# A change to a kernel

A Trainium2 kernel in raw Bass. Each change is traced through the code before it is run; then its result is given, and at the end why.

## The inputs

From the reference program:

~~~python
D_MODEL = 1024
BATCH = 1
SEQ = 256
DEPTH = 2
N_MIXERS = 2
N_MOBA = (DEPTH + 1) // 2
N_GDN = DEPTH // 2
MOBA_HEAD_DIM = 128
MOBA_HEADS = D_MODEL // MOBA_HEAD_DIM
MOBA_WIDTH = MOBA_HEADS * MOBA_HEAD_DIM
MOBA_BLOCK = 256
MOBA_TOP_K = 3
MOBA_Q_CHUNK = 64
MOBA_IN = 4 * MOBA_WIDTH
GDN_HEAD_DIM = 128
GDN_HEADS = D_MODEL // GDN_HEAD_DIM
GDN_WIDTH = GDN_HEADS * GDN_HEAD_DIM
GDN_CONV = 4
GDN_CHUNK = 64
GDN_IN = 4 * GDN_WIDTH + 2 * GDN_HEADS
DEEPNORM_ALPHA = (2.0 * DEPTH) ** 0.25
DEEPNORM_BETA = (8.0 * DEPTH) ** -0.25
LN_EPS = 1e-5
RMS_EPS = 1e-6
L2_EPS = 1e-6
ADA_INIT_SCALE = 0.1
NEG = -1e30
DEPTH_2 = 1
F32 = jnp.float32
EPS = 1e-6
MEM_LEN = 256
GRID_W = 64
CONV_W = 3
ML_HEADS = 4
ML_HEAD_DIM = 128
ML_WIDTH = ML_HEADS * ML_HEAD_DIM
ML_CHUNK = 64
NA_HEADS = 8
NA_HEAD_DIM = 64
NA_WIDTH = NA_HEADS * NA_HEAD_DIM
NA_WIN_ROWS_MAX = 8
NA_WIN_COLS = 16
XA_HEADS = 4
XA_HEAD_DIM = 128
XA_WIDTH = XA_HEADS * XA_HEAD_DIM
N_BRANCHES = 3
D_FF = 2816
def setup_inputs(seed=0):
    out = dict(first_inputs(seed))
    for name, value in second_inputs(seed + 1).items():
        if name != "x":
            out[name + "_2"] = value
    return out
def setup_inputs(seed=0):
    import zlib
    import numpy as np
    out = dict(_drawn_inputs(seed))
    spreads = {}
    factors = {'ln_g': 3.083,
     'gdn_norm_w': 25.836,
     'b_ml_igate_2': 64.0,
     'b_ml_conv_2': 21.582,
     'ml_norm_g_2': 19.131,
     'na_rpb_2': 28.637,
     'mem_norm_g_2': 8.0,
     'b_merge_gate_2': 8.0,
     'b_ffn_conv_2': 20.674,
     'ln_b': 4.091,
     'ffn_norm_g_2': 5.72}
    for name, (base, spread) in spreads.items():
        noise = np.random.default_rng([zlib.crc32(name.encode()), seed]).standard_normal(out[name].shape)
        drawn = base * np.exp(spread * noise) if base else spread * noise
        out[name] = __import__('jax').numpy.asarray(drawn.astype(out[name].dtype))
    for name, factor in factors.items():
        out[name] = (out[name] * factor).astype(out[name].dtype)
    return out
~~~

## The kernel

This version passes the check below. Parts that the changes do not touch are left out, as marked.

~~~python
from contextlib import ExitStack
import numpy as np
import concourse.bass as bass
from concourse import mybir
F32 = mybir.dt.float32
F32R = mybir.dt.float32r
ALU = mybir.AluOpType
ACT = mybir.ActivationFunctionType
X = mybir.AxisListType.X
P = 128
D = 1024
KT = D // P
S = 256
# ... lines 14 to 17 left out
EPS = 1e-6
FF = 2816
FT = FF // P
UNIT = 8
GROUP = 4
PAIR = 2
RAW = 4
ADA = 48
# ... lines 26 to 32 stand in the diff
    FIRST[_name] = _n
    _n += _count
UNITS = _n
LOADED = {n: 16 + f + (32 if f else 0) for n, f in FIRST.items()}
STRIDE = {n: 8 if n == "moba_in" else 4 for n in FIRST}
COUNT = dict(STAGES)
def place(name, n):
# ... lines 40 to 46 stand in the diff
for _name, _count in PARAMS:
    PCOL[_name] = _n
    _n += _count
NPARAM = _n
CONSTS = [("ident", P), ("fw", 3 * P), ("bw", 3 * P), ("neg", 3 * P), ("level", LEVELS * P), ("colmask", S),
          ("pick", 31)]
CCOL = {}
_n = 0
for _name, _count in CONSTS:
    CCOL[_name] = _n
    _n += _count
NCONST = _n
ML_ROWS = 36
def build(nc, io):
    ctx = ExitStack()
    with ctx:
        _program(nc, io, ctx)
def _program(nc, io, ctx):
# ... lines 65 to 74 stand in the diff
        ("_exp",): [("moba", 16), ("na", 16), ("xa", 8)],
        ("_high",): [("na", 8), ("xa", 4)],
        ("_turned", "_natural"): [("moba_v", 8), ("mem_v", 2), ("ml_v", 2), ("na_v", 2)],
        ("_hi", "_lo"): [(f"in{n}", KT) for n in range(6)] + [("in6m", 4), ("in7", KT), ("in8", KT), ("in9", FT)],
    }
    shared, start = {}, {}
    for kinds, order in turns.items():
        for kind in kinds:
            at = 0
            for tag, n in order:
                shared[tag + kind], start[tag + kind] = "turn" + kind, at
                at += n
    sems = {}
    def sem(name):
        name = shared.get(name, name)
        if name not in sems:
            sems[name] = ctx.enter_context(nc.semaphore(name))
        return sems[name]
    def after(name, n):
        return sem(name), n + start.get(name, 0)
    raw = sb("raw", [P, RAW, PAIR * UNIT * P])
    w_hi = sb("w_hi", [P, GROUP, UNIT * P], F32R)
    w_lo = sb("w_lo", [P, GROUP, UNIT * P], F32R)
    in_hi = sb("in_hi", [P, FT, S], F32R)
    in_lo = sb("in_lo", [P, FT, S], F32R)
    x_t = sb("x_t", [P, KT, S])
    proj = sb("proj", [P, 32, S])
# ... lines 102 to 107 left out
    stat = sb("stat", [P, 2, S])
# ... lines 109 to 113 left out
    small = sb("small", [P, 2, 16])
# ... lines 115 to 117 left out
    ps = ctx.enter_context(nc.psum_tensor("ps", [P, 8, 512], F32))
    def area(at, *shape, of=work):
        v = of[:, at:at + int(np.prod(shape))]
        return v.rearrange("p (a b) -> p a b", a=shape[0]) if len(shape) == 2 else v
    acc = area(0, 4, D)
    sq = area(0, KT, S)
    h_t = area(2048, KT, S)
    vnat = area(0, 2, D)
    lg = {n: [area(2048, 2, S), area(2560, 2, S)] for n in ("na", "xa")}
    pt = {n: area(3072, 2, S) for n in ("ml", "na", "xa")}
    bias = [area(4096, 2, S), area(4608, 2, S)]
    cin = [area((S + 3) * u, S + 3) for u in range(GROUP)]
    fbuf = [area(2048 + 512 * u, 2, S) for u in range(2)]
    eb = [area(2048, 4, S), area(1024, 4, S)]
    ml_vnat = area(0, 2, 4 * P)
    wsum = area(3584, 2, S)
    gsq = area(4096, 4, S)
    lsq = area(2048, 12, S)
    osq = [area(1024, 4, S), area(2048, 4, S)]
    ctm, pm, lt, aqk = ([area(1024 * n + 512 * p, 4, P) for p in range(2)] for n in range(4))
    dec, kb = area(4096, 4, P), area(4608, 2, S)
    kv_flat = memkv[:].rearrange("p a b -> p (a b)")
    vnat_flat = mem_vnat[:].rearrange("p a b -> p (a b)")
    moba_vnat = area(0, 2, D, of=kv_flat)
    lg["moba"] = [area(512 * n, 2, S, of=vnat_flat) for n in range(2)]
    pt["moba"] = area(4096, 2, S)
# ... lines 144 to 149 stand in the diff
    ident = consts[:, CCOL["ident"]:CCOL["ident"] + P]
    ones = consts[:, CCOL["fw"]:CCOL["fw"] + P]
    def pick(t, n):
        a = CCOL["pick"] + 15 - t
        return consts[:, a:a + n]
    def param(name, k=0, n=1, rows_=P):
        return params[0:rows_, PCOL[name] + k:PCOL[name] + k + n]
# ... lines 157 to 159 left out
    def half(bank, k):
        return ps[:, bank, k * S:(k + 1) * S]
    def flat(t):
        return t.rearrange("p a b -> p (a b)")
    loaded, hi_done, lo_done, unit_done, taken = (sem(n) for n in
        ("pair_loaded", "unit_hi", "unit_lo", "unit_multiplied", "bank_taken"))
    def all_taken(name, n=None):
        return GROUP + FIRST[name] + (COUNT[name] if n is None else n)
    block = ctx.enter_context(nc.Block())
    @block.sync
    def _(sp):
        sp.dma_start(params[:], io["params"]).then_inc(sem("params_in"), 16)
        early = CCOL["neg"]
        sp.dma_start(consts[:, 0:early], io["consts"][:, 0:early]).then_inc(sem("consts_in"), 16)
        sp.dma_start(x_t[:], io["x_t"]).then_inc(sem("x_in"), 16)
        def load(g, src, i=None):
            at = 0 if i is None else i
            if i is not None or g >= RAW:
                sp.wait_ge(lo_done, at * RAW * PAIR + PAIR * (g - RAW + 1))
            sp.dma_start(raw[:, g % RAW, :], src).then_inc(sem(f"slot_in{g % RAW}"), 16)
            if i is not None or g >= 2:
                sp.wait_ge(sem(f"slot_in{(g - 2) % RAW}"), at * 16 + 16 * ((g - 2) // RAW + 1))
                sp.sem_inc(loaded, 1)
        def load_stage(name, first, count):
            g = LOADED[name] // PAIR + first
            if count % RAW == 0 and g % RAW == 0 and count > RAW:
                with sp.Fori(0, count // RAW) as i:
                    for c in range(RAW):
                        load(g + c, io[name][bass.ds(i * RAW + (first + c), 1)].rearrange("a p n -> (a p) n"), i)
            else:
                for c in range(count):
                    load(g + c, io[name][first + c])
        for g in range(8):
            load(g, io["ada"][g])
        for start in (0, 4):
            with sp.Fori(start, start + 4) as i:
                for c in range(RAW):
                    src, first = (io["moba_in"], c) if c < 2 else (io["ada"], 6 + c)
                    load(8 + c, src[bass.ds(i * 2 + first, 1)].rearrange("a p n -> (a p) n"), i)
            if start == 0:
                sp.dma_start(consts[:, early:], io["consts"][:, early:]).then_inc(sem("masks_in"), 16)
# ... lines 201 to 218 stand in the diff
            for n, (w, a) in enumerate(((w_hi, in_hi), (w_hi, in_lo), (w_lo, in_hi))):
                for k in range(UNIT):
                    if tag and n < 2:
                        pe.wait_ge(*after(f"{tag}_{('hi', 'lo')[n]}", k + 1))
                    mm = pe.matmul(half(u, 0), w[:, u, k * P:(k + 1) * P], a[:, base + k, :],
                                   start=(n == 0 and k == 0), stop=(n == 2 and k == UNIT - 1))
            mm.then_inc(unit_done, 1)
        def project(name, tag, first_group=0, groups=None, base=0):
            first = FIRST[name]
            groups = COUNT[name] // GROUP if groups is None else groups
            with pe.Fori(first_group, first_group + groups) as i:
                for u in range(GROUP):
                    pe.wait_ge(lo_done, i * STRIDE[name] + (LOADED[name] + u + 1))
                    pe.wait_ge(taken, i * GROUP + (first + u + 1))
                    unit(u, tag if u == 0 else None, base)
        def project_short(name, tag, base=0, between={}):
            for n in range(COUNT[name]):
                pe.wait_ge(lo_done, LOADED[name] + n + 1)
                pe.wait_ge(taken, FIRST[name] + n + 1)
                unit(n % GROUP, tag if n == 0 else None, base)
                if n in between:
                    between[n]()
        def split_mm(out, u, blocks, start, stop):
            last = len(blocks) - 1
            for n, (w, a) in enumerate(((w_hi, in_hi), (w_hi, in_lo), (w_lo, in_hi))):
                for m, (b, k) in enumerate(blocks):
                    mm = pe.matmul(out, w[:, u, b * P:(b + 1) * P], a[:, k, :],
                                   start=start and n == 0 and m == 0, stop=stop and n == 2 and m == last)
            return mm
        def keep_warm(n, bank):
            for _ in range(n):
                pe.matmul(half(bank, 0), ident, consts[:, 0:S], start=True, stop=True)
# ... lines 251 to 265 left out
        def stream(name, n):
            pe.wait_ge(lo_done, place(name, n) + 1)
            pe.wait_ge(taken, FIRST[name] + n + 1)
# ... lines 269 to 313 left out
        pe.wait_ge(lo_done, 14)
        keep_warm(10, 6)
        pe.wait_ge(lo_done, 16)
# ... lines 317 to 320 left out
        pe.wait_ge(lo_done, place("moba_in", 12))
        add_partitions(range(0, 1), "mod_gate")
        pe.wait_ge(*after("mod_read", 1))
        def turn_v(t, bank):
            pe.wait_ge(taken, all_taken("moba_in", 25 + t))
# ... lines 326 to 339 left out
        pe.wait_ge(lo_done, LOADED["moba_out"])
# ... lines 341 to 343 left out
        def sum_total(bank, tag, name):
            pe.wait_ge(*after(f"{tag}_total", KT - 1))
            pe.matmul(half(bank, 0), ones, stat[:, 0, :], start=True, stop=True).then_inc(sem(name), 1)
# ... lines 347 to 377 left out
        for n in range(8):
            u = n % GROUP
            pe.wait_ge(lo_done, LOADED["gdn_in"] + 24 + n + 1)
            pe.wait_ge(taken, FIRST["gdn_in"] + 24 + n + 1)
# ... lines 382 to 386 left out
        pe.wait_ge(taken, all_taken("gdn_in"))
# ... lines 388 to 390 left out
        pe.wait_ge(taken, all_taken("gdn_in"))
# ... lines 392 to 496 left out
        pe.wait_ge(taken, all_taken("mem_kv"))
# ... lines 498 to 503 left out
        pe.wait_ge(taken, all_taken("w_in", 16))
# ... lines 505 to 554 left out
        pe.wait_ge(taken, all_taken("w_in", 28))
# ... lines 556 to 569 left out
        pe.wait_ge(taken, all_taken("w_in"))
# ... lines 571 to 575 left out
        first = FIRST["branch"]
        for i in range(3):
            for u in range(GROUP):
                n = first + GROUP * i + u
                pe.wait_ge(lo_done, LOADED["branch"] + GROUP * i + u + 1)
                pe.wait_ge(taken, n + 1)
                for t in range(2):
# ... lines 583 to 603 stand in the diff
        def link(ins):
            act_in[0] += 1
            ins.then_inc(sem("act_chain"), 1)
            act.wait_ge(*after("act_chain", act_in[0]))
        def high_part(r, u, i=None, stride=0):
            c = slice((r % PAIR) * UNIT * P, (r % PAIR + 1) * UNIT * P)
            if i is None:
                act.wait_ge(loaded, r // PAIR + 1)
# ... lines 612 to 616 left out
            act.copy(w_hi[:, u, :], src).then_inc(hi_done, 1)
        def high(name, n):
            if FIRST[name] + n >= GROUP:
                act.wait_ge(unit_done, FIRST[name] + n - GROUP + 1)
            high_part(place(name, n), n % GROUP)
        def project(name, evac, first_group=0, groups=None):
            first = FIRST[name]
            groups = COUNT[name] // GROUP if groups is None else groups
            with act.Fori(first_group, first_group + groups) as i:
                for u in range(GROUP):
                    act.wait_ge(unit_done, i * GROUP + (first + u + 1))
                    evac(i, u)
                    high_part(LOADED[name] + STRIDE[name] + u, u, i, STRIDE[name])
        def plain(dst):
            def evac(i, u):
                act.copy(dst[:, bass.ds(i * GROUP + u, 1), :], ps[:, u:u + 1, 0:S]).then_inc(taken, 1)
            return evac
        def split(tag, tiles, src, ready, ready_at, base=0):
            for k in range(tiles):
                act.wait_ge(*after(ready, ready_at(k)))
                act.copy(in_hi[:, base + k, :], src(k)).then_inc(sem(f"{tag}_hi"), 1)
        def square(tag, src, k):
            act.activation(sq[:, k, :], src[:, k, :], ACT.Square).then_inc(sem(f"{tag}_sq"), 1)
        def squares(tag, src, ready=None):
            for k in range(KT):
                if ready:
                    act.wait_ge(*after(ready, k + 1))
# ... lines 644 to 652 stand in the diff
        act.sem_inc(taken, GROUP)
        act.wait_ge(*after("params_in", 16))
        act.activation(cs[:], param("c", 0, 8), ACT.Silu).then_inc(sem("cs_ready"), 1)
        act.wait_ge(*after("cs_ready", 1))
        for n in range(GROUP):
            high("moba_in", n)
        split("in0", KT, lambda k: h_t[:, k, :], "h0", lambda k: k + 1)
        project("moba_in", plain(proj), groups=6)
        def copy_out(name, n, dst):
            act.wait_ge(unit_done, FIRST[name] + n + 1)
            act.copy(dst, half(n % GROUP, 0)).then_inc(taken, 1)
        def stream(name, n, dst):
            copy_out(name, n, dst)
            high(name, n + GROUP)
# ... lines 667 to 672 left out
        def attention(name, heads, finish, beside=None, round_next=None):
            for h in range(heads + 1):
                if h < heads:
                    act.wait_ge(*after(f"{name}_max", h + 1))
                    for qt in range(2):
                        act.activation(lg[name][h % 2][:, qt, :], lg[name][h % 2][:, qt, :], ACT.Exp,
                                       bias=small[:, 0, 4 * (h % 2) + qt:4 * (h % 2) + qt + 1],
                                       accum_out=small[:, 0, 4 * (h % 2) + 2 + qt:4 * (h % 2) + 3 + qt]
# ... lines 681 to 694 left out
        act.wait_ge(taken, all_taken("moba_in", 24))
# ... lines 696 to 715 left out
        def moba_finish(h):
            act.wait_ge(*after("moba_out", h + 1))
            act.copy(in_hi[:, 8 + h, :], gated[h % 2]).then_inc(sem("in1_hi"), 1)
# ... lines 719 to 725 left out
        for k in range(KT + 1):
            if k < KT:
                act.wait_ge(*after("ln0_scaled", k + 1))
                act.activation(h_t[:, k, :], sq[:, k, :], ACT.Identity, bias=ln_bias[:, 0, k:k + 1],
                               scale=mod[:, 1, 8 + k:9 + k]).then_inc(sem("h1"), 1)
            if k >= 1:
                act.wait_ge(*after("h1", k))
                act.copy(in_hi[:, k - 1, :], h_t[:, k - 1, :]).then_inc(sem("in2_hi"), 1)
        def evac_conv(i, u):
            act.wait_ge(*after("conv_free", i * GROUP + (u + 1)))
            act.copy(cin[u][:, 3:3 + S], ps[:, u, 0:S])
            act.activation(proj[:, bass.ds(i * GROUP + u, 1), :], ps[:, u:u + 1, 0:S], ACT.Copy,
                           scale=params[:, bass.ds(i * GROUP + (PCOL["gdn_conv"] + 72 + u), 1)]).then_inc(taken, 1)
# ... lines 739 to 746 left out
        act.activation(rows[0:8, 1, :], rows[0:8, 1, :], ACT.Ln, bias=1.0).then_inc(sem("gdn_ln"), 1)
        project("gdn_in", evac_conv, first_group=1, groups=5)
        for n in range(8):
            act.wait_ge(unit_done, FIRST["gdn_in"] + 24 + n + 1)
            act.copy(proj[:, 24 + n, :], half(n % GROUP, 0)).then_inc(taken, 1)
# ... lines 752 to 760 left out
        act.wait_ge(taken, all_taken("gdn_in"))
# ... lines 762 to 766 left out
        for sg in range(2):
            for p in range(2):
# ... lines 769 to 780 left out
                for m in range(2):
                    h = 2 * g + m
                    for c in range(2):
                        j = 2 * m + c
                        act.activation(kdg[p][:, j, :], ps[:, 2, j * P:(j + 1) * P], ACT.Copy,
                                       scale=gexp[:, c, h:h + 1]).then_inc(sem("gdn_kdg"), 1)
# ... lines 787 to 813 left out
        for n in range(KT):
# ... lines 815 to 817 left out
            if n in (4, 5):
                for k in range(4 * (n - 4), 4 * (n - 3)):
                    act.wait_ge(*after("mem_h", k + 1))
                    act.copy(in_hi[:, 8 + k, :], h_t[:, k, :]).then_inc(sem("in4_hi"), 1)
        squares("ln1", x_t, "ln1_centred")
        for n in range(KT):
            act.wait_ge(unit_done, FIRST["mem_kv"] + n + 1)
            act.copy(memkv[:, n, :], half(n % GROUP, 0)).then_inc(taken, 1)
# ... lines 826 to 838 left out
            if n in (5, 6):
                for k in range(4 * (n - 5), 4 * (n - 4)):
                    act.wait_ge(*after("mix_h", k + 1))
                    act.copy(in_hi[:, k, :], h_t[:, k, :]).then_inc(sem("in5_hi"), 1)
# ... lines 843 to 847 left out
        act.activation(rows[:, 2, :], rows[:, 2, :], ACT.Ln, bias=1.0).then_inc(sem("ml_ln"), 1)
        project("w_in", plain(proj), first_group=1, groups=3)
        act.wait_ge(taken, all_taken("w_in", 16))
# ... lines 851 to 866 left out
        for h in range(4):
# ... lines 868 to 878 left out
            act.activation(gsq[:, h, :], half(7, 0), ACT.Square).then_inc(sem("ml_hsq"), 1)
# ... lines 880 to 885 left out
        def high_of(name, base, h, rows_):
# ... lines 887 to 889 left out
            act.copy(in_hi[p0:p0 + rows_, base + t, :], ps[p0:p0 + rows_, 7, 0:S]).then_inc(sem(f"{name}_high"), 1)
        def gate(n):
            act.wait_ge(unit_done, FIRST["merge"] + n + 1)
            act.activation(proj[:, n, :], half(n % GROUP, 0), ACT.Identity, bias=param("merge_b", n)).then_inc(taken, 1)
            if n % 2:
                high("merge", n + GROUP)
        act.wait_ge(*after("in6m_lo", 4))
        attention("na", 8, lambda h: high_of("na", 12, h, 64), beside=gate,
                  round_next=lambda n: high("merge", n + GROUP))
        attention("xa", 4, lambda h: high_of("xa", 16, h, P), beside=lambda n: gate(16 + n),
                  round_next=lambda n: high("merge", 16 + n + GROUP))
        act.wait_ge(taken, all_taken("merge"))
        for b in range(3):
            act.activation(proj[:, 8 * b:8 * b + 8, :], proj[:, 8 * b:8 * b + 8, :], ACT.Sigmoid).then_inc(sem("gates"), 1)
        act.wait_ge(taken, all_taken("merge"))
        for n in range(COUNT["branch"]):
            high("branch", n + GROUP)
        split("in7", KT, lambda k: h_t[:, k, :], "merged", lambda k: 9 + k // 2)
        root_table()
        for n in range(KT):
# ... lines 910 to 916 stand in the diff
            for m in range(2):
                act.wait_ge(unit_done, i * GROUP + (first + 2 * m + 1))
                act.wait_ge(*after("ffn_pair_free", i * 2 + (2 * base + m + 1)))
                act.copy(cin[m][:, 1:1 + S], ps[:, 2 * m, 0:S]).then_inc(taken, 1)
                act.wait_ge(unit_done, i * GROUP + (first + 2 * m + 2))
                act.copy(fbuf[m][:, 1, :], ps[:, 2 * m + 1, 0:S]).then_inc(taken, 1)
                for u in (2 * m, 2 * m + 1):
                    high_part(LOADED["ffn_up"] + GROUP * (base + 1) + u, u, i, GROUP)
                if base:
                    act.wait_ge(*after("ffn_pair_free", i * 2 + (3 + m)))
                    act.copy(in_hi[:, bass.ds(i * 2 + (8 + m), 1), :], proj[:, bass.ds(i * 2 + m, 1), :]
                             ).then_inc(sem("in9_hi"), 1)
                act.wait_ge(*after("ffn_conv", i * 6 + (6 * base + 3 * m + 3)))
                act.activation(fbuf[m][:, 0, :], fbuf[m][:, 0, :], ACT.Gelu_apprx_tanh,
                               bias=params[:, bass.ds(i * 2 + (PCOL["ffn_conv_b"] + 2 * base + m), 1)]
                               ).then_inc(sem("ffn_gelu"), 1)
        with act.Fori(0, 4) as i:
            ffn(i, 0)
        with act.Fori(0, 7) as i:
            ffn(i, 4)
        act.wait_ge(unit_done, FIRST["ffn_down"])
        for k in range(14, FT):
# ... lines 939 to 953 stand in the diff
        def link(ins):
            count[0] += 1
            ins.then_inc(sem("dve_chain"), 1)
            dve.wait_ge(*after("dve_chain", count[0]))
        def unit_at(r, i=None, stride=0):
            c = slice((r % PAIR) * UNIT * P, (r % PAIR + 1) * UNIT * P)
            if i is None:
# ... lines 961 to 963 left out
        def low_part(src, u):
            dve.tensor_tensor(w_lo[:, u, :], src, w_hi[:, u, :].bitcast(F32), ALU.subtract).then_inc(lo_done, 1)
        def low(name, n):
            dve.wait_ge(hi_done, FIRST[name] + n + 1)
            low_part(unit_at(place(name, n)), n % GROUP)
        def low_in_loop(name, i, u):
            dve.wait_ge(hi_done, i * GROUP + (FIRST[name] + u + GROUP + 1))
            low_part(unit_at(LOADED[name] + STRIDE[name] + u, i, STRIDE[name]), u)
        def project(name, before=None, first_group=0, groups=None):
            groups = COUNT[name] // GROUP if groups is None else groups
            with dve.Fori(first_group, first_group + groups) as i:
# ... lines 975 to 992 left out
        for t in range(16):
# ... lines 994 to 997 left out
            else:
                dve.wait_ge(lo_done, t)
                ins = dve.scalar_tensor_tensor(acc[:, c, :], unit_at(t), cs[:, k:k + 1], acc[:, c, :],
                                               ALU.mult, ALU.add)
            ins.then_inc(lo_done, 1)
# ... lines 1003 to 1005 left out
        def modulation(at, chunks, column, one_plus=None):
            link(dve.tensor_tensor(flat_mod[:, KT * at:KT * (at + chunks)], ps[:, 7, column:column + KT * chunks],
                                   param("ada_b", KT * at, KT * chunks), ALU.add))
            if one_plus is not None:
                scale = flat_mod[:, one_plus * KT:one_plus * KT + KT]
# ... lines 1011 to 1019 left out
        with dve.Fori(0, 6) as i:
            for u in range(GROUP):
                r = LOADED["moba_in"] + GROUP + u
                dve.wait_ge(loaded, i * (8 // PAIR) + (r // PAIR + 1))
                dve.wait_ge(lo_done, i * 8 + r)
                a = acc[:, bass.ds(i // 2, 1), :].rearrange("p a b -> p (a b)")
                dve.scalar_tensor_tensor(a, unit_at(r, i, 8), cs[:, bass.ds((i % 2) * GROUP + u, 1)], a,
                                         ALU.mult, ALU.add).then_inc(lo_done, 1)
            for u in range(GROUP):
                low_in_loop("moba_in", i, u)
        def add_modulation(g, u):
# ... lines 1031 to 1033 left out
            dve.wait_ge(lo_done, r)
            dve.scalar_tensor_tensor(acc[:, g // 2, :], unit_at(r), cs[:, k:k + 1], acc[:, g // 2, :],
                                     ALU.mult, ALU.add).then_inc(lo_done, 1)
# ... lines 1037 to 1059 left out
        def low_of(name, base, h, rows_):
# ... lines 1061 to 1063 left out
            dve.tensor_tensor(in_lo[p0:p0 + rows_, base + t, :], ps[p0:p0 + rows_, 7, 0:S],
                              in_hi[p0:p0 + rows_, base + t, :].bitcast(F32), ALU.subtract).then_inc(sem(f"{name}_out"), 1)
# ... lines 1066 to 1070 left out
        def moba_finish(h):
# ... lines 1072 to 1074 left out
            dve.tensor_tensor(gated[h % 2], half(7, 0), proj[:, 16 + h, :], ALU.mult).then_inc(sem("moba_out"), 1)
# ... lines 1076 to 1096 left out
        def residual(name, n, gate=None, unit=None):
            y = half(n % GROUP, 0)
            dve.wait_ge(unit_done, FIRST[name] + (n if unit is None else unit) + 1)
            if gate is None:
                dve.tensor_tensor(x_t[:, n, :], x_t[:, n, :], y, ALU.add).then_inc(taken, 1)
            else:
                dve.scalar_tensor_tensor(x_t[:, n, :], y, gate, x_t[:, n, :], ALU.mult, ALU.add).then_inc(taken, 1)
# ... lines 1104 to 1108 left out
        def invert(tag):
            dve.wait_ge(*after(f"{tag}_root", 1))
            link(dve.reciprocal(stat[:, 1, :], stat[:, 1, :]))
        def scaled(src, dst, gain, k, done):
            dve.scalar_tensor_tensor(dst[:, k, :], src[:, k, :], param(gain[0], gain[1] + k),
                                     stat[:, 1, :], ALU.mult, ALU.mult).then_inc(sem(done), 1)
# ... lines 1115 to 1144 left out
        def conv(i, u):
            first = FIRST["gdn_in"]
            dve.wait_ge(taken, i * GROUP + (GROUP + first + u + 1))
# ... lines 1148 to 1175 left out
        for n in range(8):
# ... lines 1177 to 1183 left out
            if n == 6:
                dve.wait_ge(*after("gdn_len", 1))
                dve.reciprocal(rows[0:16, 5, :], rows[0:16, 5, :]).then_inc(sem("gdn_len"), 1)
# ... lines 1187 to 1192 left out
        for sg in range(2):
            for p in range(2):
# ... lines 1195 to 1200 left out
                for m in range(2):
                    h = 2 * g + m
                    dve.tensor_tensor(kb[:, m, :], half(m, 1), proj[:, 8 + h, :], ALU.mult).then_inc(sem("gdn_kb"), 1)
# ... lines 1204 to 1249 left out
        dve.reciprocal(rows[0:8, 5, :], rows[0:8, 5, :]).then_inc(sem("gdn_rms"), 1)
# ... lines 1251 to 1305 left out
        dve.wait_ge(taken, all_taken("w_in", 16))
# ... lines 1307 to 1321 left out
        for m in range(8):
# ... lines 1323 to 1330 left out
            dve.scalar_tensor_tensor(out[:, 0:S - 1], src[:, 1:S], param("ml_conv", 16 + t), out[:, 0:S - 1],
                                     ALU.mult, ALU.add).then_inc(sem("ml_conv"), 1)
            if m % 2:
                low("w_in", 16 + n + GROUP)
        for h in range(4):
# ... lines 1336 to 1358 left out
            for qt in range(2):
                dve.scalar_tensor_tensor(wsum[:, qt, :], e[:, 2 + qt, :], den[:, 2 + qt:3 + qt], wsum[:, qt, :],
                                         ALU.mult, ALU.add).then_inc(sem("ml_w"), 1)
# ... lines 1362 to 1368 left out
        dve.reciprocal(rows[0:4, 0, :], rows[0:4, 0, :]).then_inc(sem("ml_root"), 1)
# ... lines 1370 to 1377 left out
        def na_logits(h):
            dve.wait_ge(*after("na_bias", h + 1))
            dve.scalar_tensor_tensor(flat(lg["na"][h % 2]), ps[:, 4 + h % 2, :], 64.0 ** -0.5, flat(bias[h % 2]),
                                     ALU.mult, ALU.add).then_inc(sem("na_logits"), 1)
# ... lines 1382 to 1386 left out
        first = FIRST["branch"]
        for n in range(COUNT["branch"]):
            b, u = divmod(n, GROUP)
            dve.wait_ge(unit_done, first + n + 1)
# ... lines 1391 to 1398 left out
            ins.then_inc(taken, 1)
            if b:
                dve.wait_ge(taken, all_taken("branch", n + 1))
                ins = dve.tensor_tensor(dst, dst, gate, ALU.add).then_inc(sem("merged"), 1)
# ... lines 1403 to 1421 left out
        def ffn(i, base):
            first = FIRST["ffn_up"] + GROUP * base
            for m in range(2):
                dve.wait_ge(taken, i * GROUP + (GROUP + first + 2 * m + 1))
# ... lines 1426 to 1428 left out
                dve.tensor_scalar(conved, cin[m][:, 0:S], tap(0), None, ALU.mult).then_inc(sem("ffn_conv"), 1)
                for t in (1, 2):
                    dve.wait_ge(*after("ffn_conv", i * 6 + (6 * base + 3 * m + t)))
                    dve.scalar_tensor_tensor(conved, cin[m][:, t:t + S], tap(t), conved, ALU.mult, ALU.add
                                             ).then_inc(sem("ffn_conv"), 1)
                for u in (2 * m, 2 * m + 1):
                    dve.wait_ge(hi_done, i * GROUP + (first + u + GROUP + 1))
                    low_part(unit_at(LOADED["ffn_up"] + GROUP * (base + 1) + u, i, GROUP), u)
                if base:
                    dve.wait_ge(*after("in9_hi", i * 2 + (m + 1)))
                    at = bass.ds(i * 2 + (8 + m), 1)
                    dve.tensor_tensor(in_lo[:, at, :], proj[:, bass.ds(i * 2 + m, 1), :], in_hi[:, at, :].bitcast(F32),
                                      ALU.subtract).then_inc(sem("in9_lo"), 1)
                dve.wait_ge(*after("ffn_gelu", i * 2 + (2 * base + m + 1)))
                dve.wait_ge(taken, i * GROUP + (GROUP + first + 2 * m + 2))
                dve.tensor_tensor(proj[:, bass.ds(i * 2 + (2 * base + m), 1), :], fbuf[m][:, 0:1, :], fbuf[m][:, 1:2, :],
                                  ALU.mult).then_inc(sem("ffn_pair_free"), 1)
        with dve.Fori(0, 4) as i:
            ffn(i, 0)
        with dve.Fori(0, 7) as i:
            ffn(i, 4)
        for k in range(14, FT):
            dve.wait_ge(*after("in9_hi", k + 1))
# ... lines 1452 to 1465 stand in the diff
        pool.memset(acc[:], 0.0).then_inc(sem("acc_zero"), 1)
        pool.wait_ge(*after("h0", KT))
        pool.tensor_scalar(x_t[:], x_t[:], ALPHA, None, ALU.mult).then_inc(sem("x_alpha"), 1)
        def total(tag, src, ready):
            for k in range(1, KT):
                pool.wait_ge(*ready(k))
                if k == 1:
                    ins = pool.tensor_tensor(stat[:, 0, :], src[:, 0, :], src[:, 1, :], ALU.add)
                else:
                    pool.wait_ge(*after(f"{tag}_total", k - 1))
                    ins = pool.tensor_tensor(stat[:, 0, :], stat[:, 0, :], src[:, k, :], ALU.add)
                ins.then_inc(sem(f"{tag}_total"), 1)
        pool.wait_ge(*after("masks_in", 16))
        total("ln0", x_t, lambda k: (taken, all_taken("moba_out", k + 1)))
# ... lines 1480 to 1507 left out
        pool.dma_start(proj[:, 8:16, :], io["mem_t"]).then_inc(sem("mem_in"), 16)
        total("ln1", x_t, lambda k: (taken, all_taken("gdn_out", k + 1)))
# ... lines 1510 to 1515 left out
                                       ).then_inc(sem("ml_masked"), 1)
        pool.wait_ge(*after("ml_hsum", 1))
        for h in range(8):
            if h >= 2:
                pool.wait_ge(*after("na_logits", h - 1))
            pool.dma_start(bias[h % 2], io["na_bias"][h]).then_inc(sem("na_bias_in"), 16)
            pool.wait_ge(*after("na_bias_in", 16 * (h + 1)))
# ... lines 1523 to 1529 stand in the diff
    out = {
        "ident": np.eye(P),
        "fw": np.hstack([one, j <= i, zero]),
        "bw": np.hstack([zero, j >= i, one]),
        "neg": np.hstack([zero, np.where(j <= i, 0.0, NEG), NEG * one]),
        "pick": np.tile(np.arange(31) == 15, (P, 1)),
        "level": np.hstack([(i // (2 * s) == j // (2 * s)) & ((i // s) % 2 == 0) & ((j // s) % 2 == 1)
                            for s in (2 ** n for n in range(LEVELS))]),
    }
    c, w = np.arange(64), 16
    start = np.clip(c - w // 2, 0, 64 - w)
    ok = (c[None, :] >= start[:, None]) & (c[None, :] < start[:, None] + w)
    out["colmask"] = np.tile(np.where(ok, 0.0, NEG), (2, 4))
    return np.ascontiguousarray(np.hstack([out[n] for n, _ in CONSTS]).astype(np.float32))
def _pairs(blocks):
    u = blocks.shape[0]
    return np.ascontiguousarray(blocks.reshape(u // PAIR, PAIR * UNIT, P, P).transpose(0, 2, 1, 3)
                                .reshape(u // PAIR, P, PAIR * UNIT * P))
# ... lines 1548 to 1559 left out
def kernel(**inputs):
    import concourse.bacc as bacc
    from concourse.bass_utils import run_bass_kernel_spmd
    t = {k: np.asarray(v) for k, v in inputs.items()}
# ... lines 1564 to 1566 left out
    a["ada"] = np.ascontiguousarray(t["ada_w"].reshape(2, KT, P, 3, D).transpose(0, 3, 1, 2, 4)
                                    .reshape(ADA // PAIR, PAIR, P, D).transpose(0, 2, 1, 3)
                                    .reshape(ADA // PAIR, P, PAIR * D))
    moba = t["moba_w_in"][0]
    a["moba_in"] = _pairs(_by_output(np.concatenate([moba[:, :2048], moba[:, 3072:], moba[:, 2048:3072]], 1)))
    a["moba_out"] = _pairs(_by_output(t["moba_w_out"][0]))
    a["gdn_in"] = _pairs(_by_output(gdn[:, :4096]))
    a["gdn_out"] = _pairs(_by_output(t["gdn_w_out"][0]))
    a["mem_kv"] = _pairs(_by_output(t["w_mem_kv_2"][0]))
    a["w_in"] = _pairs(_by_output(np.concatenate([w_in[:, :2048], w_in[:, 2064:4112]], 1)))
    a["merge"] = _pairs(_by_output(w_in[:, 4112:]))
    a["branch"] = _pairs(np.concatenate([
        t[n][0].reshape(4, P, 8, P).transpose(2, 0, 1, 3).reshape(4, 8, P, P)
        for n in ("w_br_ml_2", "w_br_na_2", "w_br_xa_2")]))
# ... lines 1581 to 1588 stand in the diff
    wide[:, 0:8], wide[:, 32:40] = gdn[:, 4096:4104], gdn[:, 4104:4112]
    a["gdn_wg"] = np.ascontiguousarray(wide.reshape(KT, P, 40).transpose(1, 0, 2))
    gates = w_in[:, 2048:2064]
    wide = np.zeros((D, 64 + ML_ROWS), np.float32)
    wide[:, 0:4], wide[:, 32:36] = gates[:, 0:4], gates[:, 8:12]
    wide[:, 64:68], wide[:, 96:100] = gates[:, 4:8], gates[:, 12:16]
    a["ml_wg"] = np.ascontiguousarray(wide.reshape(KT, P, 64 + ML_ROWS).transpose(1, 0, 2))
    rpb = t["na_rpb_2"][0]
    q = np.arange(S)
    r, c = q // 64, q % 64
    dr = r[None, :] - r[:, None] + 7
    dc = np.clip(c[None, :] - c[:, None] + 15, 0, 30)
    a["na_bias"] = np.ascontiguousarray(rpb[:, dr, dc].reshape(8, 2, P, S).transpose(0, 2, 1, 3))
    named = {
        "c": t["c"], "ada_b": t["ada_b"], "ln_g": t["ln_g"], "ln_b": t["ln_b"], "gdn_conv": t["gdn_conv_w"][0],
# ... lines 1604 to 1610 stand in the diff
    a["params"] = np.ascontiguousarray(np.hstack([_columns(named[n]) if n in named else rows_[n] for n, _ in PARAMS]))
# ... lines 1612 to 1619 stand in the diff
~~~

## The check

Each version is built for the chip and then run in the instruction-level simulator with its race detector on. The run must end, and the outputs must be finite and agree with the reference within bounds. A version can fail by a data race, a semaphore race, a deadlock, NaN or inf, wrong values, a read of memory that it has not written, or a refusal by the build. The simulator fills memory that was never written with NaN and refuses most reads of bytes that still belong to an earlier tile. The race detector takes semaphore waits and drains, with what follows from them, as order. Queue order serves between TensorE's matmuls and transposes, except in the row-tile case below; on another engine it does not order a compute instruction's write after an earlier compute instruction's read, whatever the distance. It also counts as data races, when nothing orders them, two engines on one PSUM bank and 32-partition quadrant, reads included; two matmuls from different row tiles of one tiling mode into one bank and quadrant; and two Pool instructions in which different Q7 cores both read or both write the same 16 partitions, the cores being counted from each operand's start partition. A wait on an engine's compute instruction covers its earlier compute instructions. Most reads of SBUF or PSUM bytes last written under another tensor's name are refused, padding included.

## Change 1, to the kernel above

~~~diff
--- before.py
+++ after.py
@@ -26,7 +26,7 @@
 LEVELS = 7
 STAGES = [("moba_in", 32), ("moba_out", 8), ("gdn_in", 32), ("gdn_out", 8),
           ("mem_kv", 8), ("w_in", 32), ("merge", 24), ("branch", 12), ("w_out", 8), ("ffn_up", 44),
-          ("ffn_down", 24)]
+          ("ffn_down", FT)]
 FIRST = {}
 _n = 0
 for _name, _count in STAGES:
@@ -40,7 +40,7 @@
     return LOADED[name] + STRIDE[name] * (n // GROUP) + n % GROUP
 PARAMS = [("c", 8), ("ada_b", 48), ("ln_g", 16), ("ln_b", 16), ("gdn_conv", 96), ("gdn_norm", 1),
           ("ml_conv", 24), ("ml_conv_b", 8), ("ml_norm", 4), ("mix_norm", 8), ("mem_norm", 8),
-          ("merge_b", 24), ("ffn_norm", 8), ("ffn_conv", 66), ("ffn_conv_b", 22), ("final_norm", 8),
+          ("merge_b", 24), ("ffn_norm", 8), ("ffn_conv", 66), ("ffn_conv_b", 22),
           ("a_log", 1), ("dt_bias", 1), ("b_ig", 1), ("b_fg", 1)]
 PCOL = {}
 _n = 0
@@ -65,10 +65,10 @@
     def sb(name, shape, dt=F32):
         return ctx.enter_context(nc.sbuf_tensor(name, shape, dt))
     turns = {
-        ("_total",): [(n, KT - 1) for n in ("ln0", "ln1", "ffn", "final")],
+        ("_total",): [(n, KT - 1) for n in ("ln0", "ln1", "ffn")],
         ("_sum",): [("ln0", 1), ("ln1", 1)],
-        ("_root", "_sumsq"): [("ln0", 1), ("mem", 1), ("ln1", 1), ("mix", 1), ("ffn", 1), ("final", 1)],
-        ("_sq",): [(n, KT) for n in ("ln0", "mem", "ln1", "mix", "ffn", "final")],
+        ("_root", "_sumsq"): [("ln0", 1), ("mem", 1), ("ln1", 1), ("mix", 1), ("ffn", 1)],
+        ("_sq",): [(n, KT) for n in ("ln0", "mem", "ln1", "mix", "ffn")],
         ("_centred", "_scaled", "_x"): [("ln0", KT), ("ln1", KT)],
         ("_scores", "_logits", "_max", "_probs", "_turned_p", "_pt", "_pv", "_out"):
             [("moba", 8), ("na", 8), ("xa", 4)],
@@ -144,6 +144,9 @@
     gated = [area(4608, S), area(4864, S)]
     kdg, vb = ([area(1024 * n + 512 * p, 4, P, of=kv_flat) for p in range(2)] for n in range(2))
     qg = area(0, 4, P, of=vnat_flat)
+    gain = area(4096, D)
+    dump = area(0, D)
+    y_nat = proj[:, 0:KT, :].rearrange("p (t a) b -> p t (a b)", t=2)
     u0, wn, s1, v1 = area(4096, 4, P), area(4608, 4, P), ctm[0], ctm[1]
     def tri(base, gg):
         return proj[:, base + 2 * gg:base + 2 * gg + 2, :].rearrange("p a (c b) -> p (a c) b", c=2)
@@ -201,18 +204,23 @@
                 sp.dma_start(gdn_wg[:], io["gdn_wg"]).then_inc(sem("gate_w_in"), 16)
                 sp.dma_start(ml_wg[:], io["ml_wg"]).then_inc(sem("gate_w_in"), 16)
         for name, units in STAGES[1:]:
+            if name == "ffn_up":
+                sp.wait_ge(*after("na_logits", 8))
+                sp.dma_start(gain, io["final_gain"]).then_inc(sem("gain_in"), 16)
             pairs = units // PAIR
             head = -(LOADED[name] // PAIR) % RAW if pairs > 2 * RAW else 0
             load_stage(name, 0, head)
             load_stage(name, head, (pairs - head) // RAW * RAW)
             done = head + (pairs - head) // RAW * RAW
             load_stage(name, done, pairs - done)
-        for g in (138, 139):
+        for g in (137, 138):
             sp.wait_ge(sem(f"slot_in{g % RAW}"), 16 * (g // RAW + 1))
             sp.sem_inc(loaded, 1)
-        sp.wait_ge(*after("final_done", KT))
-        sp.dma_start(io["out"], proj[:, 0:KT, :]).then_inc(sem("out_stored"), 16)
-        sp.wait_ge(*after("out_stored", 16))
+        for t in range(2):
+            sp.wait_ge(sem("final_left"), t + 1)
+            sp.wait_ge(sem("final_right"), t + 1)
+            sp.dma_start(io["out"][t], y_nat[:, t, :]).then_inc(sem("out_stored"), 16)
+        sp.wait_ge(sem("out_stored"), 32)
     @block.tensor
     def _(pe):
         def unit(u, tag=None, base=0):
@@ -583,21 +591,40 @@
                     mm = split_mm(half(u, t), u, [(4 * t + k, 8 + 4 * i + k) for k in range(4)], True, True)
                 mm.then_inc(unit_done, 1)
         project("w_out", "in7")
-        keep_warm(4, 6)
-        sum_total(5, "ffn", "ffn_sumsq")
-        keep_warm(7, 6)
+        def seed(n):
+            pe.wait_ge(taken, all_taken("w_out", n + 1))
+            for t in range(2):
+                pe.matmul(ps[:, 4 + 2 * t + n // 4, (n % 4) * P:(n % 4 + 1) * P], x_t[:, n, t * P:(t + 1) * P], ident,
+                          start=(n % 4 == 0), stop=False)
+        for n in range(KT - 1):
+            seed(n)
+        pe.wait_ge(*after("ffn_total", KT - 1))
+        pe.matmul(half(3, 1), ones, stat[:, 0, :], start=True, stop=True).then_inc(sem("ffn_sumsq"), 1)
+        seed(KT - 1)
+        keep_warm(7, 2)
         project("ffn_up", "in8")
         first = FIRST["ffn_down"]
-        with pe.Fori(0, 2) as i:
-            for u in range(12):
-                pe.wait_ge(lo_done, i * 12 + (LOADED["ffn_down"] + u + 1))
-                if u % 3 == 0:
-                    pe.wait_ge(taken, i * 4 + (first + u // 3 + 1))
-                blocks = [(b, (8 * (u % 3) + b + 8) % FT) for b in range(UNIT if u % 3 < 2 else FT - 2 * UNIT)]
-                if u < 3:
-                    pe.wait_ge(*after("in9_lo", 8 * u + len(blocks)))
-                split_mm(ps[:, u // 3, 0:S], u % GROUP, blocks, u % 3 == 0, u % 3 == 2).then_inc(unit_done, 1)
-        sum_total(5, "final", "final_sumsq")
+        def down(k, t):
+            u = k % GROUP
+            for c in range(2):
+                cols = slice(c * 512, (c + 1) * 512)
+                for w, a in ((w_hi, in_hi), (w_hi, in_lo), (w_lo, in_hi)):
+                    mm = pe.matmul(ps[:, 4 + 2 * t + c, :], a[:, (k + 8) % FT, t * P:(t + 1) * P], w[:, u, cols],
+                                   start=False, stop=(k == FT - 1 and w is w_lo))
+            return mm
+        def open_down(k):
+            pe.wait_ge(lo_done, LOADED["ffn_down"] + k + 1)
+            pe.wait_ge(*after("in9_lo", k + 1))
+        for k in range(FT - GROUP):
+            open_down(k)
+            down(k, 0)
+            down(k, 1).then_inc(unit_done, 1)
+        for t in range(2):
+            for k in range(FT - GROUP, FT):
+                if t == 0:
+                    open_down(k)
+                mm = down(k, t)
+            mm.then_inc(sem("down_done"), 1)
     @block.scalar
     def _(act):
         act_in = [0]
@@ -644,9 +671,9 @@
                 square(tag, src, k)
         def root_table():
             link(act.activation(small[:, 1, 13:14], eps_col(EPS), ACT.Sqrt))
-        def root(tag, eps):
+        def root(tag, eps, at=(5, 0)):
             act.wait_ge(*after(f"{tag}_sumsq", 1))
-            act.activation(stat[:, 1, :], half(5, 0), ACT.Sqrt, bias=eps_col(eps), scale=1.0 / D
+            act.activation(stat[:, 1, :], half(*at), ACT.Sqrt, bias=eps_col(eps), scale=1.0 / D
                            ).then_inc(sem(f"{tag}_root"), 1)
         def eps_col(eps):
             return small[:, 1, 15:16] if eps == LN_EPS else small[:, 1, 14:15]
@@ -910,7 +937,7 @@
             high("w_out", n + GROUP)
             act.wait_ge(taken, all_taken("w_out", n + 1))
             square("ffn", x_t, n)
-        root("ffn", EPS)
+        root("ffn", EPS, (3, 1))
         split("in8", KT, lambda k: h_t[:, k, :], "ffn_h", lambda k: k + 1)
         def ffn(i, base):
             first = FIRST["ffn_up"] + GROUP * base
@@ -939,15 +966,23 @@
             act.wait_ge(*after("ffn_pair_free", 2 + k + 1))
             act.copy(in_hi[:, k - 14, :], proj[:, k, :]).then_inc(sem("in9_hi"), 1)
         first = FIRST["ffn_down"]
-        for n in range(COUNT["ffn_down"]):
-            if first + n + GROUP < UNITS:
-                high("ffn_down", n + GROUP)
-            if n == 2:
-                root_table()
-            if n % 3 == 2:
-                act.wait_ge(taken, all_taken("ffn_down", n // 3 + 1))
-                square("final", x_t, n // 3)
-        root("final", EPS)
+        for n in range(FT - GROUP):
+            high("ffn_down", n + GROUP)
+        root_table()
+        for t in range(2):
+            act.wait_ge(sem("down_done"), t + 1)
+            for c in range(2):
+                if c:
+                    act.wait_ge(sem("final_gained"), 2 * t + 1)
+                act.activation(dump[:, c * 512:(c + 1) * 512], ps[:, 4 + 2 * t + c, :], ACT.Square,
+                               accum_out=small[:, 0, 4 * t + c:4 * t + c + 1]).then_inc(sem("final_sq"), 1)
+            act.wait_ge(sem("final_sum"), t + 1)
+            act.activation(small[:, 0, 4 * t + 2:4 * t + 3], small[:, 0, 4 * t + 2:4 * t + 3], ACT.Sqrt,
+                           bias=eps_col(EPS), scale=1.0 / D).then_inc(sem("final_root"), 1)
+            act.wait_ge(sem("final_scale"), t + 1)
+            act.wait_ge(sem("final_gained"), 2 * t + 2)
+            act.activation(y_nat[:, t, 0:512], y_nat[:, t, 0:512], ACT.Copy, scale=small[:, 0, 4 * t + 3:4 * t + 4]
+                           ).then_inc(sem("final_left"), 1)
     @block.vector
     def _(dve):
         count = [0]
@@ -1452,14 +1487,25 @@
             dve.tensor_tensor(in_lo[:, k - 14, :], proj[:, k, :], in_hi[:, k - 14, :].bitcast(F32), ALU.subtract
                               ).then_inc(sem("in9_lo"), 1)
         first = FIRST["ffn_down"]
-        for n in range(COUNT["ffn_down"]):
-            if n % 3 == 2:
-                residual("ffn_down", n // 3, unit=n)
-            if first + n + GROUP < UNITS:
-                low("ffn_down", n + GROUP)
-        invert("final")
-        for k in range(KT):
-            scaled(x_t, proj, ("final_norm", 0), k, "final_done")
+        for n in range(FT - GROUP):
+            low("ffn_down", n + GROUP)
+        dve.wait_ge(*after("gain_in", 16))
+        for t in range(2):
+            dve.wait_ge(sem("down_done"), t + 1)
+            dve.tensor_tensor(y_nat[:, t, 512:D], ps[:, 5 + 2 * t, :], gain[:, 512:D], ALU.mult
+                              ).then_inc(sem("final_gained"), 1)
+            dve.wait_ge(sem("final_sq"), 2 * t + 1)
+            dve.tensor_tensor(y_nat[:, t, 0:512], ps[:, 4 + 2 * t, :], gain[:, 0:512], ALU.mult
+                              ).then_inc(sem("final_gained"), 1)
+            dve.wait_ge(sem("final_sq"), 2 * t + 2)
+            a = small[:, 0, 4 * t:4 * t + 4]
+            dve.tensor_tensor(a[:, 2:3], a[:, 0:1], a[:, 1:2], ALU.add).then_inc(sem("final_sum"), 1)
+            dve.wait_ge(sem("final_root"), t + 1)
+            dve.reciprocal(a[:, 3:4], a[:, 2:3]).then_inc(sem("final_scale"), 1)
+            dve.wait_ge(sem("final_scale"), t + 1)
+            dve.wait_ge(sem("final_gained"), 2 * t + 2)
+            dve.tensor_scalar(y_nat[:, t, 512:D], y_nat[:, t, 512:D], a[:, 3:4], None, ALU.mult
+                              ).then_inc(sem("final_right"), 1)
     @block.gpsimd
     def _(pool):
         pool.wait_ge(*after("in0_lo", KT))
@@ -1523,7 +1569,6 @@
             mask = consts[:, CCOL["colmask"]:CCOL["colmask"] + S].rearrange("p (a b) -> p a b", a=1).to_broadcast([P, 2, S])
             pool.tensor_tensor(bias[h % 2], bias[h % 2], mask, ALU.add).then_inc(sem("na_bias"), 1)
         total("ffn", sq, lambda k: after("ffn_sq", k + 1))
-        total("final", sq, lambda k: after("final_sq", k + 1))
 def _constants():
     i, j = np.meshgrid(np.arange(P), np.arange(P), indexing="ij")
     one, zero = np.ones((P, P)), np.zeros((P, P))
@@ -1581,8 +1626,8 @@
     a["w_out"] = _pairs(_by_output(t["w_out_2"][0]))
     up = _by_output(t["w_ffn_up_2"][0])
     a["ffn_up"] = _pairs(np.stack([up[:FT], up[FT:]], 1).reshape(2 * FT, KT, P, P))
-    down = t["w_ffn_down_2"][0].reshape(FT, P, KT, P).transpose(2, 0, 1, 3)
-    a["ffn_down"] = _pairs(np.concatenate([down, np.zeros((KT, 2, P, P), np.float32)], 1).reshape(24, UNIT, P, P))
+    a["ffn_down"] = _pairs(t["w_ffn_down_2"][0].reshape(FT, P, UNIT, P).transpose(0, 2, 1, 3))
+    a["final_gain"] = np.ascontiguousarray(np.tile(t["final_norm_g_2"].reshape(1, D), (P, 1)))
     a["x_t"] = _tiles(t["x"][0])
     a["mem_t"] = _tiles(t["mem_2"][0])
     wide = np.zeros((D, 40), np.float32)
@@ -1604,7 +1649,7 @@
         "gdn_norm": t["gdn_norm_w"], "ml_conv": t["w_ml_conv_2"][0], "ml_conv_b": t["b_ml_conv_2"],
         "ml_norm": t["ml_norm_g_2"], "mix_norm": t["mix_norm_g_2"], "mem_norm": t["mem_norm_g_2"],
         "merge_b": t["b_merge_gate_2"], "ffn_norm": t["ffn_norm_g_2"], "ffn_conv": t["w_ffn_conv_2"][0],
-        "ffn_conv_b": t["b_ffn_conv_2"], "final_norm": t["final_norm_g_2"],
+        "ffn_conv_b": t["b_ffn_conv_2"],
     }
     rows_ = {"a_log": _rows([t["gdn_a_log"][0]], [0]), "dt_bias": _rows([t["gdn_dt_bias"][0]], [0]),
              "b_ig": _rows(t["b_ml_igate_2"][0], [0, 32]), "b_fg": _rows(t["b_ml_fgate_2"][0], [0, 32])}
@@ -1612,8 +1657,8 @@
     a["consts"] = _constants()
     nc = bacc.Bacc("TRN2", target_bir_lowering=False, num_devices=1)
     io = {n: nc.dram_tensor(f"in_{n}", v.shape, F32, kind="ExternalInput").ap() for n, v in a.items()}
-    io["out"] = nc.dram_tensor("out_t", (P, KT, S), F32, kind="ExternalOutput").ap()
+    io["out"] = nc.dram_tensor("out_t", (2, P, D), F32, kind="ExternalOutput").ap()
     build(nc, io)
     r = run_bass_kernel_spmd(nc, [{f"in_{n}": v for n, v in a.items()}], core_ids=[0])
     out = r.results[0]["out_t"]
-    return np.ascontiguousarray(out.transpose(1, 0, 2).reshape(D, S).T)[None]
+    return np.ascontiguousarray(out.reshape(1, S, D))
~~~

### Trace

1. Hunks in diff order.
- `STAGES`: ffn_down goes from 24 to FT = 22 units. `PARAMS` drops final_norm.
- `turns`: "final" leaves the total, root, sumsq and sq lists.
- New views: `gain` = work[4096:5120], `dump` = work[0:1024], `y_nat` over proj tiles 0..7.
- SP: a gain DMA before ffn_up, tail pairs 137 and 138, two output DMAs.
- PE: `seed` writes x transposed into banks 4..7, the ffn sum moves to bank 3 half 1, keep_warm goes to bank 2, and ffn_down runs with activations stationary into banks 4..7.
- ACT and DVE: `root` takes a bank, and there is a new tail with down_done, final_sq, final_gained, final_sum, final_root, final_scale, final_left and final_right.
- Pool: the final total is removed.
- Host: ffn_down layout, final_gain, output shape.

2. Counts. FIRST["ffn_down"] = 32+8+32+8+8+32+24+12+8+44 = 208, and LOADED = 256. Units occupy raw 256..277, which is pairs g = 128..138. In `load_stage`, pairs = 11 and head = -(128) % 4 = 0. The empty head call issues nothing, eight pairs go through a two-trip Fori, and three are plain (136, 137, 138). `load(138)` increments `loaded` for 136, and the tail adds 137 and 138, a total of 139. The high part of raw 277 needs 277//2+1 = 139. Closed.

3. Buffer refill. `load(138)` waits lo_done 2*(138-3) = 270, which is unit 13's low part. That needs unit_done 208+10, from `down(9, 1)`, whose weights sit in earlier pairs. No cycle.

4. Does "final" leaving `turns` shift another start? It was last in every list, so no start moves. The new names final_sq, final_root and final_sum are now private and counted from 0, and their waits use plain `sem(...)` from 1. Closed. Dropping final_norm moves PCOL of a_log and later columns, but the host hstack walks the same PARAMS list.

5. Gain DMA. `sp.wait_ge(*after("na_logits", 8))` is 8+8 = 16 on the shared semaphore. The 8th na logits is the last printed read of bias, and Pool's DMA and mask add precede it through na_bias. gsq precedes it, since Pool waits ml_hsum before touching bias. Later printed users of work are lg and pt (2048..3584), sq and h_t (0..4096), cin (0..1036), fbuf (2048..3072) and dump (0..1024). None reaches 4096. Could SP block w_out weights? They are issued earlier. Load 105 already needs lo_done 204, which is the last branch unit, while the na logits need no ffn_up weights. No cycle. DVE waits gain_in 16 before its read.

6. Seeds. `seed(n)` waits taken for w_out n+1, the DVE residual write of x_t[:, n]. No later printed line writes x_t. Output is x_t slice transposed times ident: partition = token, column = model dim, at column (n%4)*128 of bank 4+2t+n//4. For n=0, banks 4 and 6 start. n=1..3 use start=False on columns whose bits were just cleared, so they overwrite. n=4 starts banks 5 and 7. All 512 columns of the four banks are then set. The Trainium skill's PSUM page states that one start clears the whole bank's bits and that a later matmul adds where they are set.

7. Does anything clear banks 4..7 before `down`? The sum now goes to `half(3, 1)`, keep_warm to bank 2, and project ffn_up writes `half(u, 0)` for banks 0..3. None does. Earlier xa readers of banks 4..7 precede branch and w_out, because their outputs feed in_hi and in_lo for branch, and the seed waits on DVE's w_out residual.

8. Bank 3 half 1. Its matmul waits ffn_total 7, hence ffn_sq 8, hence taken w_out 8, so DVE has finished reading bank 3 half 0. ACT's `root("ffn", EPS, (3, 1))` then reads bank 3. Can PE write bank 3 meanwhile? seed(7) hits banks 5 and 7, keep_warm bank 2, and ffn_up unit 0 waits in8_hi, which ACT issues after root. Closed. keep_warm on bank 2 follows seed(7), which waits for all w_out takes.

9. `down` indices. Channel tile k sits at in_hi[(k+8)%22]: k=0 at 8, k=13 at 21, k=14 at 0, k=21 at 7. That matches the in-loop writes at 8+ and the tail's `k - 14`. The wait in9_lo k+1 counts 14 in the loop plus 8 in the tail = 22, and each DVE low follows its in9_hi. Stationary is [128 ff, 128 tokens] and moving [128 ff, 512], one bank exactly. Both operands are F32R, as before.

10. Host layout. reshape(FT,P,UNIT,P).transpose(0,2,1,3) gives [k, model tile, ff, model col], and `_pairs` puts ff on partitions and unit, block, column along the row. So w[:, u, cols] is model dims in order. Correct.

11. Weight reuse. `high("ffn_down", n+4)` waits 208+n+1. n=0 waits 209, from `down(0,1)`; n=17 waits 226, from `down(17,1)`. Exactly 18 increments exist. Slot u is read by both t before that increment. Units 18..21 stay resident for both final passes, and nobody overwrites them. unit_done 226 is the last value needed. The removed taken waits guarded banks 0..3, which down no longer writes.

12. Final pass t=0. down_done 1 follows the last bank 4 and 5 matmul, and PE completes in order. PE continues only in 6 and 7. ACT squares bank 4 while DVE multiplies bank 5. ACT enters bank 5 after final_gained 1, and DVE enters bank 4 after final_sq 1. No shared bank, no cycle. t=1: ACT in 6 and DVE in 7 after down_done 2, swapping at final_gained 3 and final_sq 3. Closed.

13. Is y_nat's first write ordered after old reads of proj 0..7? DVE waits down_done, PE had waited in9_lo 22, and that covers DVE's own low reads and, through in9_hi, ACT's copies. For `dump`, the cin reads by DVE are covered likewise. The second `dump` write at t=1 follows ACT's wait on final_sum 1, which follows final_sq 2. y_nat is t, (a b): tiles 0..3 and 4..7, shape [P, 2, 1024], so the stores of t=0 and writes of t=1 are disjoint.

14. Scalars. sum (DVE, final_sq 2t+2), then sqrt (ACT, final_sum), reciprocal (DVE, final_root), own wait final_scale t+1, own wait final_gained 2t+2, then scale. ACT waits final_scale and final_gained before its half. Every same-engine read has a wait. Columns 0..3 and 4..7 of small are distinct. DVE takes one PSUM input each time. The formula x * gain / sqrt(sum/1024 + EPS) matches the old one.

15. Output. SP waits left and right t+1, stores [P, 1024] to out[t], and waits 32 for both full increments. reshape(1, S, D) gives token t*128+p. Correct.

16. Semaphores. About eight more names exist; the total cannot be formed from the printed lines.

17. Weighing. The riskiest access is `down` accumulating on the seeds in banks 4..7 through the whole ffn_up stage. It is closed by the move of the sum to `half(3, 1)` and of keep_warm to bank 2. The gain DMA is closed by the na_logits wait. No fault was found; what remains is the semaphore total and the left-out lines. The forecast is a pass.

Verdict before the run: it passes the check (chance of passing: 84 in 100).

### Result

The version passed the check. It also gave the right result on a Trainium2 chip.

## Why change 1 passed

A near version deadlocked:

~~~text
DeadlockException: Deadlock detected!
simulate(): machine quiescent with 8 timeline(s) still parked — deadlock:
  The program has branches, so an instruction said to be still to come may never run.
  Core 0: SP is stuck at I-642 (EventSemaphore, just before kernel.py:222): slot_in3 (Sem111) is 544 and must be >= 560. Everything found on this core that adds to it has run; SP I-622 (DMACopy, kernel.py:182) is the last in program order.
  Core 0: ACT is stuck at I-7304 (TensorCopy, kernel.py:644): pair_loaded (Sem100) is 138 and must be >= 139. SP I-642 (EventSemaphore, just before kernel.py:222) would add 1, but SP is stuck at it.
[cut]
~~~

From that version to this one:

~~~diff
--- before.py
+++ after.py
@@ -214,5 +214,5 @@
             done = head + (pairs - head) // RAW * RAW
             load_stage(name, done, pairs - done)
-        for g in (138, 139):
+        for g in (137, 138):
             sp.wait_ge(sem(f"slot_in{g % RAW}"), 16 * (g // RAW + 1))
             sp.sem_inc(loaded, 1)
~~~

Most easily broken was the bookkeeping after `("ffn_down", FT)`. The stage now has 22 units, raw 256 to 277, in pairs 128 to 138. `load` signals two pairs late, so loads 2 to 138 give `loaded` 137 increments, and the tail must add the last two. `for g in (137, 138)` does so: slots 1 and 2 reach 16·35 = 560, and `loaded` ends at 139, which `high_part` needs for raw 276 and 277 (`r // PAIR + 1`).

The near version had `(138, 139)`. Pair 138 is in slot 2, so its wait passed and gave 138. Pair 139 does not exist: slot 3 gets pairs 3, 7, ..., 135, 34 loads or 544, while the wait asks 560. These are the message's numbers, and ACT is parked at 138 of 139.

The deciding rule comes from the code: a wait may ask only for loads that are issued. The message confirms it.

The other risk, products added onto the seeds, holds because the sum goes to `half(3, 1)` and `keep_warm` to bank 2. No start then clears banks 4 to 7 before `down`; that a start clears its whole bank's bits over the quadrants written is the Trainium skill's PSUM page. A version with those left in place was not run.

The trace in hindsight. The forecast was right. Step 2 decided it: pairs 128 to 138, with `load(138)` signalling 136 and the tail giving 139. Steps 6, 7, 11 and 12 close the seeds, the weight slots and the bank swap. Step 5 rested partly on left-out lines, with its "last printed read of bias", and step 16 left the semaphore total open. The pass settles both for this version: the build accepted the semaphores and no race was reported. The chip's right result is separate evidence.

To carry over. When a stage's unit count changes under a loader that signals pairs late, recompute the last pair, each slot's final load count and the consumer's last `loaded` value, and check the hand-written tail against all three.
